# A change to a kernel

A Trainium2 kernel in Tile. Each change is traced through the code before it is run; then its result is given, and at the end why.

## The inputs

From the reference program:

~~~python
D_MODEL = 1024
BATCH = 1
SEQ = 2048
DEPTH = 1
DEC_BATCH = 8
DEC_SEQ = 4
PAST_LEN = 16384
PAGE_SIZE = 128
N_META = 16
D_MIX = D_MODEL
LRU_WIDTH = D_MIX // 2
LRU_HEADS = 8
LRU_HEAD_DIM = LRU_WIDTH // LRU_HEADS
LRU_C = 8.0
CONV_K = 4
SSD_INNER = D_MIX - LRU_WIDTH
SSD_HEAD_DIM = 64
SSD_HEADS = SSD_INNER // SSD_HEAD_DIM
SSD_GROUPS = 2
SSD_STATE = 128
SSD_CONV_DIM = SSD_INNER + 2 * SSD_GROUPS * SSD_STATE
SSD_CHUNK = 128
D_FF = 3 * D_MODEL
FFN_CONV_K = 3
P_IN = 2 * LRU_WIDTH + SSD_INNER + SSD_CONV_DIM + SSD_HEADS
EPS = 1e-6
kernel_name = "hymba_rglru_ssd_convffn_step"
_first_inputs = setup_inputs
_narrow_inputs = setup_inputs
~~~

The reference program's inputs, by name, type and shape:

~~~text
x_prompt: float32 [1, 2048, 1024]
x_sample: float32 [8, 4, 1024]
state_lru_conv: float32 [1, 8, 3, 512]
state_lru_h: float32 [1, 8, 512]
state_ssd_conv: float32 [1, 8, 3, 1024]
state_ssd: float32 [1, 8, 8, 64, 128]
state_ffn_conv: float32 [1, 8, 2, 6144]
meta_tokens: float32 [16, 1024]
norm_mix: float32 [1, 1024]
w_in: float32 [1, 1024, 2568]
lru_conv_w: float32 [1, 4, 512]
lru_conv_b: float32 [1, 512]
lru_wa: float32 [1, 8, 64, 64]
lru_ba: float32 [1, 512]
lru_wx: float32 [1, 8, 64, 64]
lru_bx: float32 [1, 512]
lru_a_param: float32 [1, 512]
lru_out_norm: float32 [1, 512]
ssd_conv_w: float32 [1, 4, 1024]
ssd_conv_b: float32 [1, 1024]
ssd_dt_bias: float32 [1, 8]
ssd_a_log: float32 [1, 8]
ssd_d: float32 [1, 8]
ssd_out_norm: float32 [1, 512]
w_out: float32 [1, 1024, 1024]
norm_ffn: float32 [1, 1024]
ffn_w_up: float32 [1, 1024, 6144]
ffn_conv_w: float32 [1, 3, 6144]
ffn_conv_b: float32 [1, 6144]
ffn_w_down: float32 [1, 3072, 1024]
norm_final: float32 [1024]
~~~

## The kernel

This version passes the check below. Parts that the changes do not touch are left out, as marked.

~~~python
import contextlib
import itertools
import math
import concourse.bass as bass
import concourse.tile as tile
from concourse import mybir
F32 = mybir.dt.float32
F32R = mybir.dt.float32r
BF16 = mybir.dt.bfloat16
AF = mybir.ActivationFunctionType
ALU = mybir.AluOpType
MUL, ADD, SUB, MAX = ALU.mult, ALU.add, ALU.subtract, ALU.max
PSUM = bass.MemoryType.PSUM
DRAM = bass.MemoryType.DRAM
P = 128
D = 1024
NS, NSS, NM = 8, 4, 16
SROWS = NS * NSS
MISC = SROWS + NM
NT = 16
EPS = 1e-6
GC1 = 0.044715
GC0 = math.sqrt(2.0 / math.pi)
PLAN_A = [["m", 0, 1], [2, 3, 4], [5, 6, 7], [8, 9, 10], [11, 12, 13], [14, 15]]
PLAN_B = [["m", 0, 1, 2, 3], [4, 5, 6, 7], [8, 9, 10, 11], [12, 13, 14, 15]]
NMAX = 384
SMALL = [("lcw", (4, 4)), ("lcb", (4,)), ("scw", (8, 4)), ("scb", (8,)), ("ba", (4,)), ("bx", (4,)), ("apar", (4,)), ("lon", (4,)), ("son", (4,)), ("dvec", (4,)), ("dtb", (8,)), ("alog", (8,)), ("st_lh", (4, 8)), ("st_lc", (4, 8, 3)), ("st_sc", (8, 8, 3)), ("w_dt", (8, 8)), ("U", (128,)), ("M1", (128,)), ("ones", (128,)), ("wa", (4, 128)), ("wx", (4, 128))]
SMALL_W = sum(math.prod(z) for _, z in SMALL)
NFMAX = 546
AHEAD = 2
START = len(PLAN_A[0])
START2 = 3 * START + 1
GT_BUFS = 2
LOADS_B1, LOADS_B, SPLITS_B = 4, 3, 3
SLOTS = {
    "first": {
        2: "dt_turn R0", 7: "seg0 decays R1", 9: "chunk20", 10: "gates0 misc0", 11: "gates1 misc1",
        12: "gates2 misc2 chunk30", 13: "chunk40 seg1 chunk21 gates3 R2", 14: "chunk31 norm0 scan lru0",
        15: "lru1 seg2 norm1 chunk41", 16: "chunk22 lru2", 17: "chunk32 lru3", 18: "chunk42 norm2 ssd0", 19: "ssd1",
        20: "ssd2 rstd0 ssd3", 22: "turn0", 23: "rstd1 turn1", 24: "turn2", 28: "turn3", 29: "turn4", 31: "turn5",
    },
    "mid": {
        1: "dt_turn", 2: "R0", 4: "decays", 6: "seg0 R1", 10: "gates0 chunk20", 11: "gates1 chunk30 seg1",
        12: "chunk40 R2 gates2", 13: "gates3 scan chunk21", 14: "chunk31 lru0", 15: "seg2 norm0 chunk41 lru1",
        16: "chunk22 norm1 lru2", 17: "lru3 chunk32", 18: "chunk42 ssd0 rstd0 norm2", 19: "ssd1", 20: "ssd2",
        21: "ssd3", 23: "rstd1 turn0", 25: "turn1 turn2", 27: "turn3", 29: "turn4", 31: "turn5",
    },
    "mid2": {
        1: "dt_turn", 2: "R0", 5: "decays", 6: "seg0 R1", 10: "chunk20 gates0", 11: "gates1 chunk30 seg1",
        12: "gates2 chunk40 R2", 13: "gates3 chunk21 scan", 14: "chunk31 lru0", 15: "seg2 lru1 chunk41 norm0",
        16: "chunk22 norm1 lru2", 17: "chunk32 lru3", 18: "chunk42 ssd0", 19: "ssd1", 20: "ssd2 rstd0", 21: "turn0",
        22: "ssd3", 23: "rstd1 turn1", 26: "turn2", 29: "turn3",
    },
    "last": {
        0: "dt_turn", 2: "R0", 5: "decays", 6: "seg0 R1", 9: "chunk20", 10: "gates0 chunk30 seg1",
        11: "gates1 chunk40", 12: "gates2 chunk21", 13: "gates3 scan chunk31", 14: "gain lru0",
        15: "chunk41 norm0 lru1", 16: "norm1 lru2", 17: "norm2 lru3", 19: "ssd0 ssd1", 20: "rstd0 ssd2",
        21: "turn0 turn1 ssd3", 22: "turn2 rstd1", 23: "turn3 turn4 norm3", 24: "turn5 norm4 turn6", 25: "turn7",
        26: "turn8", 27: "turn9",
    },
}
class Bag:
    pass
def build(tc, i, o):
    nc = tc.nc
    V, A, G, PE = nc.vector, nc.scalar, nc.gpsimd, nc.tensor
    ld = nc.sync.dma_start
    prog = []
    with contextlib.ExitStack() as es:
        es.enter_context(tc.manual_schedule(engines={mybir.EngineType.PE}))
        cp = es.enter_context(tc.tile_pool(name="const", bufs=1))
        wp = es.enter_context(tc.tile_pool(name="w", bufs=3))
        pp = es.enter_context(tc.tile_pool(name="ps", bufs=2, space=PSUM))
        hp = es.enter_context(tc.tile_pool(name="h", bufs=1))
        dp = es.enter_context(tc.tile_pool(name="scr", bufs=1, space=DRAM))
        xr = es.enter_context(tc.tile_pool(name="xr", bufs=1, side="right"))
        side = es.enter_context(contextlib.ExitStack())
        hh = side.enter_context(tc.tile_pool(name="hh", bufs=1, side="right"))
        phase = es.enter_context(contextlib.ExitStack())
        ja = phase.enter_context(tc.tile_pool(name="ja", bufs=1))
        junks = [lambda: ja.tile([P, D], BF16, name="junk", tag="junk")]
        raws = []
        def row_tile():
            return xr.tile([P, D], F32, name="x", tag="x", bufs=3)
        ident = cp.tile([P, P], F32, name="ident", tag="ident")
        gain = cp.tile([P, D], F32, name="gain", tag="gain")
        neghalf = cp.tile([P, 1], F32, name="neghalf", tag="neghalf")
        x2d = [dp.tile([P, D], F32, name=f"x2_{t}", tag=f"x2_{t}") for t in range(NT)]
        x2m = dp.tile([SROWS + 2, D], F32, name="x2_m", tag="x2_m")
        def psum(tag):
            return pp.tile([P, 512], F32, name=tag, tag=tag)
        def divide(hi, lo, raw, E=V):
            A.activation(hi, raw, AF.Copy)
            E.tensor_tensor(lo, raw, hi.bitcast(F32), op=SUB)
        class Plain:
            def __init__(self, src, room=lambda: wp.tile([P, 1024], F32, name="wraw", tag="wraw", bufs=2)):
                self.src, self.room = src, room
            def load(self):
                self.raw = self.room()
                ld(self.raw, self.src)
            def split(self, E=V):
                hi, lo = (wp.tile([P, 1024], F32R, name=nm, tag=nm) for nm in ("whi", "wlo"))
                divide(hi, lo, self.raw, E)
                self.out = hi, lo, self.raw
        def mms(ps, pairs):
            for k, (l, r) in enumerate(pairs):
                PE.matmul(ps, l, r, start=(k == 0), stop=(k == len(pairs) - 1))
        def group_mm(ps, w, h, n0, n1):
            mms(ps[:, :n1 - n0], [(w[z][:, c * P:(c + 1) * P], h[y][:, c, n0:n1])
                                  for c in range(8) for z, y in ((0, 0), (0, 1), (1, 0))])
        def tile_mm(ps, w2, yh, yl, ks, off, T, lo_last=False):
            seq = []
            for z, (wh, wl, _) in enumerate(w2):
                y = [[h[:, ks[2 * z + j], off:off + T] for h in (yh, yl)] for j in range(2)]
                w = [[h[:, j * 512:j * 512 + 512] for h in (wh, wl)] for j in range(2)]
                prs = [((y[j][0], w[j][0]), (y[j][0], w[j][1]), (y[j][1], w[j][0])) for j in range(2)]
                if lo_last:
                    prs = [(p[0], p[2]) for p in prs] + [(p[1],) for p in prs]
                seq += [m for p in prs for m in p]
            mms(ps[:T, :], seq)
        def rstd_tile():
            return hp.tile([P, 1], F32, name="rstd", tag="rstd", bufs=4)
        def sum_squares(x, rows, width, ss=None):
            if ss is None:
                ss = hp.tile([P, 1], F32, name="nss", tag="nss", bufs=4)
            A.activation(junks[-1]()[:rows, :width], x, AF.Square, accum_out=ss[:rows])
            return ss
        def rstd_of(ss, rows, width):
            r = rstd_tile()
            G.tensor_scalar(r[:rows], ss[:rows], 1.0 / width, EPS, op0=MUL, op1=ADD)
            G.tensor_tensor(r[:rows], r[:rows], neghalf[:rows], op=ALU.pow)
            return r
        class Normed:
            def __init__(self, tiles):
                self.tiles = tiles
                self.h = None
                self.x = {}
            def alloc(self):
                if self.h is None:
                    self.h = [hh.tile([P, 8, NFMAX], F32R, name=nm, tag=nm) for nm in ("hhi", "hlo")]
            def load(self, q):
                src, off, rows = self.tiles[q]
                x = self.x[q] = row_tile()
                v, load = src()
                if load:
                    ld(x[:rows], v)
                return x if load else v
            def norm(self, q, y=None):
                rows = self.tiles[q][2]
                if y is None:
                    y = self.load(q)
                x = self.x[q]
                r = rstd_of(sum_squares(y[:rows], rows, D), rows, D)
                V.scalar_tensor_tensor(x[:rows], y[:rows], r[:rows], gain[:rows], op0=MUL, op1=MUL)
            def turn(self, q, half):
                self.alloc()
                x = self.x[q]
                _, off, rows = self.tiles[q]
                hhi, hlo = self.h
                c0 = 4 * half
                ps = psum("tr")
                for c in range(4):
                    PE.transpose(ps[:, c * rows:(c + 1) * rows], x[:rows, (c0 + c) * P:(c0 + c + 1) * P],
                                 ident[:rows, :rows])
                pv = ps[:, 0:4 * rows].rearrange("p (c t) -> p c t", c=4)
                hv = hhi[:, c0:c0 + 4, off:off + rows]
                A.activation(hv, pv, AF.Copy)
                V.tensor_tensor(hlo[:, c0:c0 + 4, off:off + rows], pv, hv.bitcast(F32), op=SUB)
        class Halves:
            def __init__(self, tiles, pairs):
                self.tiles = tiles
                self.pairs = pairs
                self.h = None
                self.x = {}
            def norm(self, q):
                rows, load = self.tiles[q]
                x = self.x[q] = k.spare_row() if q == 3 else row_tile()
                y = load(x)
                r = rstd_of(sum_squares(y[:rows], rows, D), rows, D)
                V.scalar_tensor_tensor(x[:rows], y[:rows], r[:rows], gain[:rows], op0=MUL, op1=MUL)
            def turn(self, p, stage):
                if self.h is None:
                    self.h = [k.hb.tile([P, 2, 4, 256], F32R, name=f"h{z}", tag=f"h{z}") for z in range(7)]
# ... lines 184 to 192 left out
                def hi(z):
                    return self.h[z][:, 0, :, off:off + n]
                def lo(z):
                    return self.h[z][:, 1, :, off:off + n]
                def room():
                    return raws[-1]()[:, :4 * n].rearrange("p (c t) -> p c t", c=4)
                def given(z):
                    A.activation(hi(z), pv, AF.Copy)
                    V.tensor_tensor(lo(z), pv, hi(z).bitcast(F32), op=SUB)
                def own(z, raw, E=G):
                    A.activation(hi(z), raw, AF.Copy)
                    E.tensor_tensor(lo(z), raw, hi(z).bitcast(F32), op=SUB)
                if stage == 0:
                    self.t3 = room()
                    A.activation(self.t3, pv, AF.Copy)
                elif stage == 1:
                    self.t1 = room()
                    V.tensor_tensor(self.t1, self.t3, pv, op=SUB)
                    given(B11)
                elif stage == 2:
                    self.t2 = room()
                    V.tensor_tensor(self.t2, pv, self.t1, op=SUB)
                    V.tensor_tensor(self.t3, pv, self.t3, op=SUB)
                    given(B22)
                    own(T1, self.t1)
                    own(T3, self.t3)
                else:
                    t4 = room()
                    V.tensor_tensor(t4, pv, self.t2, op=SUB)
                    given(B21)
                    own(T2, self.t2)
                    own(T4, t4, V)
        def add(fn, *srcs):
            prog.append((fn, srcs))
        def weave(main, side):
            for k, (fn, srcs) in enumerate(main):
                add(fn, *srcs)
                for task in side.get(k, ()):
                    add(task)
            assert all(k < len(main) for k in side)
        k = Bag()
        for nm, v in list(locals().items()):
            if nm != "k":
                setattr(k, nm, v)
        k.tail = lambda: None
        h_b = Normed(b_tiles(k))
        phase_a(k, h_b)
        phase_b(k, h_b)
        flat = [s if hasattr(s, "load") else Plain(s) for fn, srcs in prog for s in srcs]
        loaded, split, used = 0, 0, 0
        early = sum(len(srcs) for _, srcs in prog[:k.begin_b]) + 2
        begin = contextlib.ExitStack()
        order = {mybir.EngineType.DVE, mybir.EngineType.Activation, mybir.EngineType.Pool}
        begin.enter_context(tc.manual_schedule(engines=order))
        for n, (fn, srcs) in enumerate(prog):
            if n < START:
                fn()
                continue
            if n == START2:
                begin.close()
            bound = len(flat) if n > k.begin_b else early
            b = n > k.begin_c
            while loaded < min(bound, used + len(srcs) + (LOADS_B if b else LOADS_B1 if n > k.begin_b else AHEAD)):
                flat[loaded].load()
                loaded += 1
            while split < min(bound, used + len(srcs) + (SPLITS_B if b else AHEAD if n >= START2 else 0)):
                flat[split].split(*(() if split else (G,)))
                split += 1
            ws = [z.out for z in flat[used:used + len(srcs)]]
            used += len(srcs)
            if fn is k.tail:
                end = es.enter_context(tc.manual_schedule(engines=order))
                continue
            fn(*ws)
def b_tiles(k):
    tiles, off = [], 0
    for t in PLAN_B[0]:
        rows = SROWS + 2 if t == "m" else P
        tiles.append((lambda t=t: (k.x2m if t == "m" else k.x2d[t], True), off, rows))
        off += rows
    return tiles
def b_halves(k, si):
    tiles, pairs = [], []
    for z, q in enumerate((0, 2, 1, 3)):
        def rows(x, q=q):
            k.ld(x, k.x2d[PLAN_B[si][q]])
            return x
        tiles.append((P, rows))
        if z % 2:
            pairs.append(((z - 1, 0), (z, 0), P, z // 2 * P))
    return k.Halves(tiles, pairs)
def softplus_small(k, pool, x, n):
    V, A = k.V, k.A
    def t(nm):
        return pool.tile([P, n], F32, name=nm, tag="sp_" + nm + str(n), bufs=1)
    ax, e, s, s2, p = t("ax"), t("e"), t("s"), t("s2"), t("p")
    V.scalar_tensor_tensor(ax, x, -1.0, x, op0=MUL, op1=MAX)
    A.activation(e, ax, AF.Exp, scale=-1.0)
    V.tensor_scalar(s, e, 2.0, None, op0=ADD)
    V.reciprocal(s, s)
    V.tensor_tensor(s, s, e, op=MUL)
    V.tensor_tensor(s2, s, s, op=MUL)
# ... lines 295 to 297 left out
    V.scalar_tensor_tensor(p, p, 1.0, s, op0=ADD, op1=MUL)
    V.tensor_scalar(ax, x, 0.0, None, op0=MAX)
    V.scalar_tensor_tensor(x, p, 2.0, ax, op0=MUL, op1=ADD)
G0 = 7 * NS
W0 = G0 + 3
def g7(z):
    return z[:, 0:G0].rearrange("p (b k) -> p b k", k=7)
def s4(z):
    return z.rearrange("p (b k) -> p b k", k=NSS)
def v8(z):
    return z.rearrange("p (h d) -> p h d", h=8)
def phase_a(k, h_b):
    V, A, G, PE, ld, i, o, psum, ident = k.V, k.A, k.G, k.PE, k.ld, k.i, k.o, k.psum, k.ident
    add, gain = k.add, k.gain
    c = {}
    E = Bag()
    def x_src(t):
        return i["x_misc"] if t == "m" else i["x_p"][t * P:(t + 1) * P, :]
    def columns(si):
        cols, off = [], 0
        for t in PLAN_A[si]:
            rows = MISC if t == "m" else P
            cols.append((t, off, rows))
            off += rows
        return cols, off
    norms = [k.Normed([(lambda t=t: (x_src(t), True), off, rows) for t, off, rows in columns(si)[0]])
             for si in range(len(PLAN_A))] + [h_b]
    def begin():
        rows = []
        for q in range(len(norms[0].tiles)):
            rows.append(norms[0].load(q))
            if q < 2:
                ld(*((gain, i["gmix"]) if q else (ident, i["ident"])))
        return rows
    def setup():
        ca = k.phase.enter_context(k.tc.tile_pool(name="ca", bufs=1))
        sp = k.phase.enter_context(k.tc.tile_pool(name="sa", bufs=2))
        E.ca, E.sp = ca, sp
        packed = ca.tile([P, SMALL_W], F32, name="packed", tag="packed")
        for z in (slice(0, SMALL_W - 1024), slice(SMALL_W - 1024, SMALL_W)):
            ld(packed[:, z], i["small"][:, z])
        pos = 0
        for nm, shp in SMALL:
            w = math.prod(shp)
            v = packed[:, pos:pos + w]
            if len(shp) == 2:
                v = v.rearrange("p (a b) -> p a b", a=shp[0])
            elif len(shp) == 3:
                v = v.rearrange("p (a b c) -> p a b c", a=shp[0], b=shp[1])
            c[nm] = v
            pos += w
        for nm, shp in (("Um", [MISC, MISC]), ("M1m", [MISC, MISC]), ("bmask", [MISC, 9]), ("sel", [16, 8])):
            c[nm] = ca.tile(shp, F32, name=nm, tag=nm)
            ld(c[nm], i[nm])
        for nm, shp, dt in (("wdt", [P, 8, 16], F32R), ("k2", [P, 4], F32), ("nk2", [P, 4], F32), ("hc", [P, 4], F32),
                            ("o_lc", [P, 4, 9, 3], F32), ("o_lh", [P, 4, 9], F32), ("o_sc", [P, 8, 9, 3], F32),
                            ("halo", [P, 12, 3], F32), ("M1r", [P, P], F32R), ("M1mr", [MISC, MISC], F32R)):
            c[nm] = ca.tile(shp, dt, name=nm, tag=nm)
        wdt, wraw = c["wdt"], c["w_dt"]
        V.tensor_copy(wdt[:, :, 0:8], wraw)
        V.tensor_tensor(wdt[:, :, 8:16], wraw, wdt[:, :, 0:8].bitcast(F32), op=SUB)
        V.tensor_copy(c["M1r"], c["M1"])
        V.tensor_copy(c["M1mr"], c["M1m"])
        A.activation(c["alog"], c["alog"], AF.Exp)
        V.tensor_scalar(c["alog"], c["alog"], -1.0, None, op0=MUL)
        for nm, f in (("scw", 0.5), ("scb", 0.5), ("ba", 0.5), ("bx", 0.5), ("apar", -1.0)):
# ... lines 364 to 368 left out
    x0 = []
    for q in range(len(norms[0].tiles)):
        add(lambda q=q: (q or x0.extend(begin()), norms[0].norm(q, x0[q])))
        for h in range(2 if q else 0):
            add(lambda q=q, h=h: norms[0].turn(q - 1, h))
    for h in range(2):
        add(lambda h=h: norms[0].turn(len(x0) - 1, h))
    add(setup)
    for si in range(len(PLAN_A)):
        phase_a_tile(k, E, c, si, columns(si), norms[si], norms[si + 1], x_src)
    def end():
        for nm in ("o_lc", "o_lh", "o_sc"):
            ld(o[nm], c[nm])
        ld(o["o_sp"], E.S)
    add(end)
def phase_a_tile(k, E, c, si, columns, norm, norm2, x_src):
    V, A, G, PE, ld, i, o, psum, ident = k.V, k.A, k.G, k.PE, k.ld, k.i, k.o, k.psum, k.ident
    first, last = si == 0, si == len(PLAN_A) - 1
    cols, N = columns
    nt = len(cols)
    W = (W0 + N - SROWS) if first else N + 3
    NC = W - 3
    main = []
    T_ = Bag()
    def tmp(nm, width=NMAX + 3, bufs=2, rows=P, tag=None):
        return E.sp.tile([rows, width], F32, name=nm, tag=tag or nm, bufs=bufs)
    def project(w):
        ps = psum("mm")
        k.group_mm(ps, w, norm.h, 0, N)
        return ps
    def conv(g, ps, w, b, st, st_out):
        buf = tmp("xr", bufs=2)
        if first:
            b8 = g7(buf)
            G.tensor_copy(b8[:, :, 0:3], st)
            G.memset(buf[:, G0:W0], 0.0)
            A.activation(b8[:, :, 3:7], s4(ps[:, 0:SROWS]), AF.Copy)
            A.activation(buf[:, W0:W], ps[:, SROWS:N], AF.Copy)
            G.tensor_copy(st_out[:, 0:NS, :], b8[:, :, 4:7])
        else:
            G.tensor_copy(buf[:, 0:3], c["halo"][:, g, :])
            A.activation(buf[:, 3:W], ps[:, :N], AF.Copy)
        G.tensor_copy(st_out[:, NS, :] if last else c["halo"][:, g, :], buf[:, W - 3:W])
        cv = tmp("cv", bufs=3)
        A.activation(cv[:, 3:W], buf[:, 3:W], AF.Identity, scale=w[:, 3:4], bias=b)
# ... lines 414 to 416 left out
    def dt_main():
        hhi, hlo = norm.h
        ps = psum("yy")
        for z in range(8):
            PE.matmul(ps[:16, :N], c["wdt"][:, z, :], hhi[:, z, :N], start=(z == 0), stop=False)
            PE.matmul(ps[:16, :N], c["wdt"][:, z, :], hlo[:, z, :N], start=False, stop=(z == 7))
        T_.dtT = tmp("dtT", NMAX, rows=16, tag="gq")
        A.activation(T_.dtT[:, :N], ps[:16, :N], AF.Copy)
    def dt_turn():
        dt = T_.dt = E.sp.tile([P, 3, 8], F32, name="dt", tag="dt")
# ... lines 427 to 434 left out
        T_.dtA = E.sp.tile([P, 3, 8], F32, name="dtA", tag="dtA")
        V.tensor_tensor(T_.dtA[:, :nt, :], dt[:, :nt, :], c["alog"][:, None, :].to_broadcast([P, nt, 8]), op=MUL)
        dh = E.sp.tile([P, 3, 8], F32R, name="dh", tag="dh")
        dl = E.sp.tile([P, 3, 8], F32, name="dl", tag="dl")
# ... lines 439 to 441 left out
    def masks(q):
        return (c["Um"], c["M1m"]) if cols[q][0] == "m" else (c["U"], c["M1"])
    def decays():
# ... lines 445 to 455 left out
        if first:
            T = MISC
            dm = E.sp.tile([T, 9, 8], F32, name="dtm", tag="dtm", bufs=1)
# ... lines 459 to 469 left out
    def make_R(q):
        T = cols[q][2]
        R = T_.R[q] = [E.sp.tile([P, 8 * P], F32R, name=nm, tag=nm, bufs=1) for nm in ("Rhi", "Rlo")]
        dh, dl = T_.dsp
        for r, d in zip(R, (dh, dl)):
            G.tensor_tensor(r[:T, 0:8 * T].rearrange("p (h t) -> p h t", h=8),
                            masks(q)[0][:, None, :].to_broadcast([T, 8, T]),
                            d[:T, q, :, None].to_broadcast([T, 8, T]), op=MUL)
    def seg(q):
        T = cols[q][2]
        m1 = c["M1mr"] if cols[q][0] == "m" else c["M1r"]
        L = T_.L[q] = tmp("L", 8 * P, bufs=1)
        for g in range(2):
            gs = slice(g * 4 * T, (g + 1) * 4 * T)
            ps = psum("sg")
            for z, R in enumerate(T_.R[q]):
                PE.matmul(ps[:T, 0:4 * T], m1, R[:T, gs], start=(z == 0), stop=(z == 1))
            A.activation(L[:T, gs], ps[:T, 0:4 * T], AF.Exp)
    T_.xbc = []
    def xbc_main(j):
        def fn(w):
            cv = conv(4 + j, project(w), c["scw"][:, j, :], c["scb"][:, j:j + 1], c["st_sc"][:, j], c["o_sc"][:, j])
            th = tmp("th", bufs=2)
            A.activation(th[:, 3:W], cv[:, 3:W], AF.Tanh)
            xo = tmp(f"xbc{j}", NMAX, bufs=1)
            if first:
                V.scalar_tensor_tensor(s4(xo[:, 0:SROWS]), g7(th)[:, :, 3:7], 1.0, g7(cv)[:, :, 3:7], op0=ADD, op1=MUL)
                V.scalar_tensor_tensor(xo[:, SROWS:N], th[:, W0:W], 1.0, cv[:, W0:W], op0=ADD, op1=MUL)
            else:
                V.scalar_tensor_tensor(xo[:, :N], th[:, 3:W], 1.0, cv[:, 3:W], op0=ADD, op1=MUL)
            T_.xbc.append(xo)
        return fn
    T_.q = [Bag() for _ in cols]
    def chunk2(q):
# ... lines 504 to 516 left out
        Gm = E.sp.tile([P, 2, P], F32, name="Gm", tag="Gm", bufs=1)
# ... lines 518 to 527 left out
    def gsl(g):
        return slice(256 * g, 256 * g + 256)
    def misc_blocks(b0, b1):
        t, off, T = cols[0]
        Q, xbc = T_.q[0], T_.xbc
        if b0 == 0:
            Q.psi, Q.psi2 = psum("yy"), psum("yy")
            Q.cm = []
            for g in range(2):
                cm = tmp("cm", NMAX, bufs=1, tag=f"sacc{g}").rearrange("p (b t) -> p b t", b=NS)
                Q.cm.append(cm)
                G.memset(cm, 0.0)
                for b in range(NS):
                    A.activation(cm[:, b, 4 * b:4 * b + 4], xbc[6 + g][:, off + 4 * b:off + 4 * b + 4], AF.Copy)
        for b in range(b0, b1):
            bm = tmp("bm", NMAX, rows=MISC, tag="gq")[:, 0:256]
            V.tensor_scalar(bm, Q.bt[:T], c["bmask"][:, b:b + 1], None, op0=MUL)
            psn = psum("tr")
            for g in range(2):
                PE.matmul(psn[:, gsl(g)], bm[:, g * P:(g + 1) * P], Q.xdd[:T, gsl(g)], start=True, stop=True)
            if b == NS:
                E.S = tmp("S", 512, bufs=1)
                V.tensor_copy(E.S, psn)
                continue
            s = tmp("sst", 512, bufs=3, tag="xo")
            ld(s, i["st_ss"][b])
            for g in range(2):
                PE.matmul((Q.psi2 if g else Q.psi)[:T, 0:256], Q.cm[g][:, b, :], s[:, gsl(g)],
                          start=(b == 0), stop=(b == NS - 1))
            tot = Q.etot[:, 8 * b:8 * b + 8]
            G.tensor_tensor(v8(s[:, :]), v8(s[:, :]), tot[:, :, None].to_broadcast([P, 8, 64]), op=MUL)
            V.tensor_tensor(s, s, psn, op=ADD)
            ld(o["o_ss"][b], s)
    def chunk3(q):
        t, off, T = cols[q]
        Q, xbc = T_.q[q], T_.xbc
        psy = psum("sg" if t == "m" else "yy")
        for h in range(8):
            z = (h % 2) * 64
            PE.matmul(psy[z:z + 64, h // 2 * T:(h // 2 + 1) * T], Q.xdt[:T, h * 64:(h + 1) * 64], Q.L3[:, h, :],
                      start=True, stop=True)
        if q == 0:
            T_.ys = E.sp.tile([P, 4, NMAX], F32, name="ys", tag="ys", bufs=1)
# ... lines 571 to 575 left out
        else:
            psi = psum("yy")
            for g in range(2):
                PE.matmul(psi[:T, gsl(g)], xbc[6 + g][:, off:off + T], E.S[:, gsl(g)], start=True, stop=True)
            V.tensor_tensor(v8(yt[:T]), v8(psi[:T, :]), Q.ecs[:, :, None].to_broadcast([T, 8, 64]), op=MUL)
        for j in range(4):
# ... lines 582 to 585 left out
    def chunk4(q):
        t, off, T = cols[q]
        Q, xbc = T_.q[q], T_.xbc
        if t != "m":
            psn = psum("yy")
            for g in range(2):
                PE.matmul(psn[:, gsl(g)], Q.bt[:T, g * P:(g + 1) * P], Q.xdd[:T, gsl(g)], start=True, stop=True)
            V.tensor_tensor(E.S, E.S, psn, op=ADD)
        pst = psum("tr")
# ... lines 595 to 598 left out
    T_.xc, T_.h = {}, []
    def lru_main(j):
        def fn(w):
            T_.xc[j] = conv(j, project(w), c["lcw"][:, j, :], c["lcb"][:, j:j + 1], c["st_lc"][:, j], c["o_lc"][:, j])
        return fn
    def lru_gates(j):
        if j == 0:
            T_.a4 = E.sp.tile([P, 4, NMAX + 3], F32, name="a4", tag="a4", bufs=1)
            T_.m4 = E.sp.tile([P, 4, NMAX + 3], F32, name="m4", tag="m4", bufs=1)
# ... lines 608 to 610 left out
        psa, psx = psum("sg"), psum("sg")
        PE.matmul(psa[:, :NC], c["wa"][:, j, :], xc[:, 3:W], start=True, stop=True)
        PE.matmul(psx[:, :NC], c["wx"][:, j, :], xc[:, 3:W], start=True, stop=True)
        A.activation(th[:, 3:W], psa[:, :NC], AF.Tanh, scale=0.5, bias=c["ba"][:, j:j + 1])
        A.activation(thi[:, 3:W], psx[:, :NC], AF.Tanh, scale=0.5, bias=c["bx"][:, j:j + 1])
# ... lines 616 to 619 left out
        V.scalar_tensor_tensor(m4[:, j, 3:W], thi[:, 3:W], 1.0, th[:, 3:W], op0=ADD, op1=MUL)
        T_.h.append(xi)
    def lru_scan():
        a4, m4, hc = T_.a4, T_.m4, c["hc"]
        A.activation(m4[:, :, 3:W], m4[:, :, 3:W], AF.Sqrt)
        for j in range(4):
# ... lines 626 to 636 left out
            G.tensor_copy(hc[:, j:j + 1], h[:, W - 1:W])
            if last:
                G.tensor_copy(c["o_lh"][:, j, NS:NS + 1], h[:, W - 1:W])
    def finish(part, j, y, gv):
        if part == 0 and j == 0:
            T_.y = [E.sp.tile([P, 8, NMAX], F32R, name=nm, tag=nm, bufs=1) for nm in ("yhi", "ylo")]
            T_.sacc = [tmp(f"sacc{z}", NMAX, bufs=1) for z in range(2)]
        yhi, ylo = T_.y
        sacc = T_.sacc[part]
        z = 4 * part + j
        A.activation(yhi[:, z, :N], y, AF.Identity, scale=gv[:, j:j + 1])
        V.scalar_tensor_tensor(ylo[:, z, :N], y, gv[:, j:j + 1], yhi[:, z, :N].bitcast(F32), op0=MUL, op1=SUB)
        if j == 0:
            A.activation(sacc[:, :N], y, AF.Square)
        else:
            sq = tmp("gq", NMAX)
            A.activation(sq[:, :N], y, AF.Square)
            G.tensor_tensor(sacc[:, :N], sacc[:, :N], sq[:, :N], op=ADD)
    def gate_main(j):
        def fn(w):
            ps = project(w)
            gt, sq = tmp("gt", NMAX, bufs=GT_BUFS), tmp("gq", NMAX)
            T_.gt = getattr(T_, "gt", {})
            T_.gt[j] = gt
            A.activation(gt[:, :N], ps[:, :N], AF.Copy)
            A.activation(sq[:, :N], ps[:, :N], AF.Square)
            V.scalar_tensor_tensor(sq[:, :N], sq[:, :N], 1.0 / GC1, gt[:, :N], op0=ADD, op1=MUL)
            A.activation(sq[:, :N], sq[:, :N], AF.Tanh, scale=GC0 * GC1)
            V.scalar_tensor_tensor(gt[:, :N], sq[:, :N], 1.0, gt[:, :N], op0=ADD, op1=MUL)
        return fn
    def lru_out(j):
        gt, h = T_.gt[j], T_.h[j]
        if first:
            V.scalar_tensor_tensor(s4(gt[:, 0:SROWS]), s4(gt[:, 0:SROWS]), 0.5, g7(h)[:, :, 3:7], op0=MUL, op1=MUL)
            V.scalar_tensor_tensor(gt[:, SROWS:N], gt[:, SROWS:N], 0.5, h[:, W0:W], op0=MUL, op1=MUL)
        else:
            V.scalar_tensor_tensor(gt[:, :N], gt[:, :N], 0.5, h[:, 3:W], op0=MUL, op1=MUL)
        finish(0, j, gt[:, :N], c["lon"])
    def z_main(j):
        def fn(w):
            ps = project(w)
            gt, sq = tmp("gt", NMAX, bufs=GT_BUFS), tmp("gq", NMAX)
            T_.gt[j] = gt
            A.activation(gt[:, :N], ps[:, :N], AF.Copy)
            A.activation(sq[:, :N], ps[:, :N], AF.Tanh, scale=0.5)
            V.scalar_tensor_tensor(gt[:, :N], sq[:, :N], 1.0, gt[:, :N], op0=ADD, op1=MUL)
        return fn
    def ssd_out(j):
        y = T_.ys[:, j, :N]
        V.scalar_tensor_tensor(y, T_.gt[j][:, :N], 0.5, y, op0=MUL, op1=MUL)
        finish(1, j, y, c["son"])
    T_.rs = {}
    def out_rstd(part):
        ps = psum("yy")
        for q, (t, off, T) in enumerate(cols):
            PE.matmul(ps[:T, q:q + 1], T_.sacc[part][:, off:off + T], c["ones"][:, 0:1], start=True, stop=True)
        for q, (t, off, T) in enumerate(cols):
            r = T_.rs[part, q] = k.hp.tile([P, 1], F32, name="ors", tag="ors", bufs=8)
            V.tensor_scalar(r[:T], ps[:T, q:q + 1], 1.0 / 512, EPS, op0=MUL, op1=ADD)
            G.tensor_tensor(r[:T], r[:T], k.neghalf[:T], op=ALU.pow)
    T_.xo = {}
    def out_main(half, part, q):
        hcol = slice(half * 512, half * 512 + 512)
        def fn(*w):
            t, off, T = cols[q]
            if w:
                T_.w2 = w
            if part == 0:
                x = T_.xo[q] = tmp("xo", 512, bufs=3)
                ld(x[:T], x_src(t)[:, hcol])
            ps = psum("mm")
            k.tile_mm(ps, T_.w2, T_.y[0], T_.y[1], range(4 * part, 4 * part + 4), off, T)
            x = T_.xo[q]
            V.scalar_tensor_tensor(x[:T], ps[:T, :], T_.rs[part, q][:T], x[:T], op0=MUL, op1=ADD)
            if part == 1:
                if t == "m":
                    ld(k.x2m[0:SROWS, hcol], x[0:SROWS, :])
                    ld(k.x2m[SROWS:SROWS + 2, hcol], x[MISC - 2:MISC, :])
                else:
                    ld(k.x2d[t][:, hcol], x)
        return fn
    for j in range(8):
        main.append((xbc_main(j), (i["w_in"][12 + j],)))
    main.insert(int(first), (dt_main, ()))
    for j in range(4):
        main.append((lru_main(j), (i["w_in"][j],)))
    for j in range(4):
        main.append((gate_main(j), (i["w_in"][4 + j],)))
    for j in range(4):
        main.append((z_main(j), (i["w_in"][8 + j],)))
    for half in range(2):
        for part in range(2):
            for q in range(nt):
                main.append((out_main(half, part, q), () if q else tuple(i["w_out"][half, part, z] for z in range(2))))
    S = SLOTS["first" if first else "last" if last else "mid2" if len(norm2.tiles) < 3 else "mid"]
    nn = len(norm2.tiles)
    tasks = {"dt_turn": dt_turn, "decays": decays, "scan": lru_scan}
    for p in range(2):
        tasks[f"rstd{p}"] = lambda p=p: out_rstd(p)
    for q in range(nt):
        for nm, fn in (("R", make_R), ("seg", seg), ("chunk2", chunk2), ("chunk3", chunk3), ("chunk4", chunk4)):
            tasks[f"{nm}{q}"] = lambda q=q, fn=fn: fn(q)
    for j in range(4):
        for nm, fn in (("gates", lru_gates), ("lru", lru_out), ("ssd", ssd_out)):
            tasks[f"{nm}{j}"] = lambda j=j, fn=fn: fn(j)
    if first:
        for z in range(3):
            tasks[f"misc{z}"] = lambda z=z: misc_blocks(3 * z, 3 * z + 3)
    if last:
        tasks["gain"] = lambda: ld(k.gain, i["gffn"])
    for q in range(nn):
        tasks[f"norm{q}"] = lambda q=q: norm2.norm(q)
        for h in range(2):
            tasks[f"turn{2 * q + h}"] = lambda q=q, h=h: norm2.turn(q, h)
    side = {slot: [tasks.pop(nm) for nm in names.split()] for slot, names in S.items()}
    assert not tasks
    k.weave(main, side)
F0 = 6 * NS
UW = F0 + 2 + 512
NB = 4
NBLK = 24 // NB
def phase_b(k, h_b):
    V, A, G, PE, ld, i, o, psum = k.V, k.A, k.G, k.PE, k.ld, k.i, k.o, k.psum
    c = {}
    E = Bag()
    def setup():
        k.phase.close()
        cb = k.phase.enter_context(k.tc.tile_pool(name="cb", bufs=1))
        E.sp = k.phase.enter_context(k.tc.tile_pool(name="sb", bufs=2))
        for nm, shp in (("fcw", [P, 48, 3]), ("fcb", [P, 48]), ("sel4", [P, SROWS])):
            c[nm] = cb.tile(shp, F32, name=nm, tag=nm)
            ld(c[nm], i[nm])
        c["o_fc"] = cb.tile([P, 48, 9, 2], F32, name="o_fc", tag="o_fc")
        ld(c["o_fc"][:, :, 0:NS, :], i["st_fc"])
        turn = itertools.count()
        k.raws.append(lambda: tmp("cu"[next(turn) % 2], UW, CB)[:, :512])
        k.spare_row = lambda: tmp("wraw2", D, 2)
        k.junks.append(lambda: tmp("c", UW, CB).bitcast(BF16))
    CB, PARTS = 3, 7
    def tmp(nm, width, bufs):
        return E.sp.tile([P, width], F32, name=nm, tag=nm, bufs=bufs)
    k.begin_b = len(k.prog)
    k.add(setup)
    kept = {kk: [k.dp.tile([P, 2, 512], F32, name=f"wk{kk}_{z}", tag=f"wk{kk}_{z}") for z in range(4)]
            for kk in range(24)}
    def E_tile(nm, n, bufs):
        return E.sp.tile([P, 2, n], F32R, name=nm, tag=nm, bufs=bufs)
    class Value:
        late = True
        def __init__(self, kk):
            self.kk = kk
        def load(self):
            self.raw = tmp("wraw2", 1024, 2)
            ld(self.raw[:, 512:1024], i["w_up"][24 + self.kk, :, 512:1024])
        def split(self, E=V):
            hl = self.out = E_tile("ws", 512, PARTS)
            k.divide(hl[:, 0], hl[:, 1], self.raw[:, 512:1024], E)
    class Kept:
        late = True
        def __init__(self, kk, z):
            self.kk, self.z = kk, z
        def load(self):
            self.out = E_tile("ws", 512, PARTS)
            ld(self.out.bitcast(F32), kept[self.kk][self.z])
        def split(self, E=V):
            pass
    class Sums:
        def __init__(self, kk):
            room = {} if not kk else {"room": k.row_tile}
            self.kk = kk
            self.parts = []
            self.g = k.Plain(i["w_up"][kk], **room)
            self.v = k.Plain(i["w_up"][24 + kk], **({"room": lambda: tmp("wraw2", D, 2)} if kk else {}))
        def add(self):
            g0, g1, v0, v1 = (x.raw[:, y:y + 512] for x in (self.g, self.v) for y in (0, 512))
            G.tensor_tensor(v1, v0, v1, op=ADD)
            G.tensor_tensor(v0, g0, v0, op=SUB)
            G.tensor_tensor(g0, v1, g0, op=SUB)
            G.tensor_tensor(g1, g1, g0, op=SUB)
            self.raw = g0, v0, v1, g1
        def part(self, z):
            hl = E_tile("ws", 512, PARTS)
            k.divide(hl[:, 0], hl[:, 1], self.raw[z])
            self.parts.append(hl)
        def keep(self):
            for z in range(4):
                ld(kept[self.kk][z], self.parts[z].bitcast(F32))
    S = []
    for si in range(len(PLAN_B)):
        t = Bag()
        t.si, t.first = si, si == 0
        t.N = NFMAX if t.first else 256
        t.u0 = F0 if t.first else 0
        t.W = t.u0 + 2 + 512
        t.qs = PLAN_B[si]
        t.acc, t.p, t.pm, t.ss = {}, {}, {}, {}
        t.banks = itertools.cycle(("sg", "tr") if t.first else ("sg",))
        t.norm = h_b if t.first else b_halves(k, si)
        S.append(t)
    def load_acc(t, q):
        z = "m" if q == "m" else [z for z in t.qs if z != "m"][q]
        if z == "m":
            x = tmp("wraw2", D, 2)
            ld(x[:SROWS], k.x2m[0:SROWS])
        else:
            x = tmp("acc", D, 5)
            ld(x, k.x2d[z])
        t.acc[q] = (z, x)
    def product(t, wts, z):
        ps = psum(next(banks))
        h = t.norm.h[z]
        k.mms(ps[:, :256], [(wts[y1][:, n * P:(n + 1) * P], h[:, y2, n, :])
                            for n in range(4) for y1, y2 in ((0, 0), (0, 1), (1, 0))])
        return ps[:, :256]
    def halves(w, y):
        return [w[z][:, y * 512:(y + 1) * 512] for z in range(2)]
    B11, B21, B22, T4, T1, T2, T3 = range(7)
    def put(u, half, ps, s):
        V.tensor_tensor(u[:, 2 + 256 * half:258 + 256 * half], s, ps, op=ADD)
    def whole(t, g, tag, w):
        u = tmp("u", UW, 3)
        u6 = u[:, 0:F0].rearrange("p (b k) -> p b k", k=6)
        for n0, n1 in ((0, 274), (274, NFMAX)):
            ps = psum(tag)
            k.group_mm(ps, w, t.norm.h, n0, n1)
            if n0 == 0:
                A.activation(u6[:, :, 2:6], s4(ps[:, 0:SROWS]), AF.Copy)
                A.activation(u[:, F0:F0 + n1 - SROWS], ps[:, SROWS:n1], AF.Copy)
            else:
                A.activation(u[:, F0 + n0 - SROWS:t.W], ps[:, :n1 - n0], AF.Copy)
        return conv(t, g, u)
    def whole_g(t, kk):
        def fn(w):
            t.cg = whole(t, kk, "mm", w)
            A.activation(t.cg[:, 2:t.W], t.cg[:, 2:t.W], AF.Gelu_apprx_tanh)
        return fn
    def whole_v(t, kk):
        def fn(w):
            join(t, kk, t.cg, whole(t, 24 + kk, "yy", w))
        return fn
    def join(t, kk, cg, cv):
        W = t.W
        ph = t.p[kk] = E_tile("ph", 512, 6)
        if t.first:
            t.pm[kk] = tmp("pm", SROWS, 6)
            def v6(z):
                return z[:, 0:F0].rearrange("p (b k) -> p b k", k=6)[:, :, 2:6]
            V.tensor_tensor(s4(t.pm[kk]), v6(cg), v6(cv), op=MUL)
        p = cv[:, t.u0 + 2:W]
        V.tensor_tensor(p, cg[:, t.u0 + 2:W], p, op=MUL)
        k.divide(ph[:, 0], ph[:, 1], p)
    banks = itertools.cycle(("mm", "tr", "yy"))
    def first_part(t, kk):
        def fn(w):
            q = t.cur = Bag()
            q.kk = kk
            ps = product(t, halves(w, 0), B11)
            q.s1 = tmp("s1", 256, 1)
            A.activation(q.s1, ps, AF.Copy)
            ps = product(t, halves(w, 1), B21)
            q.ug = tmp("u", UW, 3)
            put(q.ug, 0, ps, q.s1)
        return fn
# ... lines 900 to 914 left out
    def third_part(t, kk):
        def fn():
            q = t.prev
            put(q.uv, 0, product(t, (q.v[:, 0], q.v[:, 1]), T4), q.s3)
            cv = conv(t, 24 + kk, q.uv)
            put(q.ug, 1, product(t, (q.w4[:, 0], q.w4[:, 1]), B22), q.s2)
            cg = conv(t, kk, q.ug)
            A.activation(cg[:, 2:t.W], cg[:, 2:t.W], AF.Gelu_apprx_tanh)
            join(t, kk, cg, cv)
        return fn
# ... lines 925 to 938 left out
    def down_mms(t, b, q, js, ps):
        first, last = js[0] == 0, js[-1] == NB - 1
        seq = []
        for j in js:
            y = [t.p[b * NB + j][:, z2, q * P:(q + 1) * P] for z2 in range(2)]
            wh, wl = (t.w2[j // 2][z2][:, j % 2 * 512:j % 2 * 512 + 512] for z2 in range(2))
            seq += [(y[0], wh), (y[0], wl), (y[1], wh)]
        for n, (l, r) in enumerate(seq):
            PE.matmul(ps, l, r, start=first and n == 0, stop=last and n == len(seq) - 1)
    def down_add(t, b, half, q, ps):
        xv = t.acc[q][1][:, half * 512:half * 512 + 512]
        V.tensor_tensor(xv, xv, ps, op=ADD)
        if b == NBLK - 1:
            t.ss[q, half] = k.sum_squares(xv, P, 512, t.sums[:, 2 * q + half:2 * q + half + 1])
    def down(t, b, half, q):
        def fn(*w):
            if w:
                t.w2 = w
            ps = psum(next(t.banks))
            if q == "m":
                samples(t, b, half, ps)
                return
            down_mms(t, b, q, range(NB), ps)
            down_add(t, b, half, q, ps)
        return fn
    def down_all(t, b):
        def early(*w):
            t.w2 = w
            t.open = [psum(("mm", "yy")[q % 2]) for q in range(4)]
            for q in range(4):
                down_mms(t, b, q, range(NB - 1), t.open[q])
        def late(q):
            down_mms(t, b, q, [NB - 1], t.open[q])
            down_add(t, b, 0, q, t.open[q])
        return [(early, tuple(i["w_down"][0, b * NB // 2 + y] for y in range(NB // 2))),
                (down(t, b, 0, "m"), ())] + [(lambda q=q: late(q), ()) for q in range(4)]
    def store(t, q):
        z, x = t.acc[q]
        rows = SROWS if z == "m" else P
        ss = [t.ss[q, h] for h in range(2)]
        r = k.rstd_tile()
        G.tensor_scalar(r[:rows], ss[0][:rows], 1.0 / D, EPS, op0=MUL, op1=ADD)
        G.tensor_scalar(r[:rows], ss[1][:rows], 1.0 / D, r[:rows], op0=MUL, op1=ADD)
        G.tensor_tensor(r[:rows], r[:rows], k.neghalf[:rows], op=ALU.pow)
        dst = o["y_s"] if z == "m" else o["y_p"][z * P:(z + 1) * P, :]
        for h in range(2):
            hs = slice(h * 512, h * 512 + 512)
            V.scalar_tensor_tensor(x[:rows, hs], x[:rows, hs], r[:rows], k.gain[:rows, hs], op0=MUL, op1=MUL)
            ld(dst[:, hs], x[:rows, hs])
    def samples(t, b, half, ps):
        hs = slice(half * 512, half * 512 + 512)
        for j in range(NB):
# ... lines 991 to 998 left out
        if b == NBLK - 1 and half == 1:
            load_acc(t, "m")
            x = t.acc["m"][1]
            for h in range(2):
# ... lines 1003 to 1006 left out
                t.ss["m", h] = k.sum_squares(x[:SROWS, hs], SROWS, 512, t.sums[:, 8 + h:9 + h])
    def downs(t, b, half, **room):
        r = []
        for n, q in enumerate((["m"] if t.first else []) + [0, 1, 2, 3]):
            r.append((down(t, b, half, q), () if n else tuple(
                k.Plain(i["w_down"][half, b * NB // 2 + y], **room) for y in range(NB // 2))))
        return r
    add = k.add
    def due(kk, b0):
        r = [(b, half) for b in range(NBLK - 2) for half in range(2) if kk == NB * b + b0 + half]
        return r + [(NBLK - 2, 0)] * (kk == 21)
    def accs(t):
        t.sums = k.hp.tile([P, 10], F32, name="sums", tag="sums", bufs=2)
        for q in range(4):
            load_acc(t, q)
    def first_super_tile(t):
# ... lines 1023 to 1044 left out
        def end():
            k.side.close()
            t.banks = itertools.cycle(("sg", "mm", "yy"))
            k.hb = k.es.enter_context(k.tc.tile_pool(name="hb", bufs=1, side="right", reuse_waits="tile"))
# ... lines 1049 to 1069 left out
        last = t is S[-1]
# ... lines 1071 to 1079 left out
            def ring():
                return E_tile("ws", 512, PARTS).bitcast(F32).rearrange("p a b -> p (a b)")
# ... lines 1082 to 1084 left out
        side = {}
# ... lines 1086 to 1091 left out
        for n, (fn, srcs) in enumerate(rest):
# ... lines 1093 to 1106 left out
OUTS = {
# ... lines 1108 to 1110 left out
def layout(inp):
# ... lines 1112 to 1115 left out
    def chan(v, g):
        return v.reshape((g, P) + v.shape[1:]).swapaxes(0, 1)
    a["x_p"] = inp["x_prompt"][0]
    a["x_misc"] = np.concatenate([inp["x_sample"].reshape(SROWS, D), inp["meta_tokens"]], 0)
    w_in = inp["w_in"][0]
# ... lines 1121 to 1142 left out
    for nm, w in (("wa", inp["lru_wa"][0]), ("wx", inp["lru_wx"][0])):
# ... lines 1144 to 1159 left out
    same = (blk[:, None] == blk[None, :]).astype(f)
# ... lines 1161 to 1163 left out
    a["sel"] = np.tile(np.eye(8, dtype=f), (2, 1))
    a["sel4"] = np.tile(np.eye(SROWS, dtype=f), (P // SROWS, 1))
# ... lines 1166 to 1169 left out
    def seq(z, k):
        z = np.asarray(z).reshape(P, -1, 9, k).transpose(2, 3, 1, 0).reshape(9, k, -1)
        return z[NS][None, None], z[:NS][None]
# ... lines 1173 to 1181 left out
def kernel(**inputs):
    import concourse.bacc as _bacc
    from concourse.bass_utils import run_bass_kernel_spmd as _run
    arrays = layout(inputs)
    nc = _bacc.Bacc("TRN2", target_bir_lowering=False, num_devices=1)
    i = {k: nc.dram_tensor("in_" + k, a.shape, mybir.dt.from_np(a.dtype), kind="ExternalInput").ap()
         for k, a in arrays.items()}
    o = {k: nc.dram_tensor("out_" + k, s, F32, kind="ExternalOutput").ap() for k, s in OUTS.items()}
    with tile.TileContext(nc) as tc:
        build(tc, i, o)
    r = _run(nc, [{"in_" + k: a for k, a in arrays.items()}], core_ids=[0]).results[0]
    return unlayout({k: r["out_" + k] for k in OUTS})
~~~

## The check

Each version is built for the chip and then run in the instruction-level simulator with its race detector on. The run must end, and the outputs must be finite and agree with the reference within bounds. A version can fail by a data race, a semaphore race, a deadlock, NaN or inf, wrong values, a read of memory that it has not written, or a refusal by the build. The simulator fills memory that was never written with NaN and refuses most reads of bytes that still belong to an earlier tile. Tile gives a tile its slot at its first write; tiles of one tag take their slots in the order in which the code first writes them, while other ready work may be reordered; a deadlock over slots is found when the kernel is built.

## Change 1, to the kernel above

~~~diff
--- before.py
+++ after.py
@@ -31,7 +31,7 @@
 START = len(PLAN_A[0])
 START2 = 3 * START + 1
 GT_BUFS = 2
-LOADS_B1, LOADS_B, SPLITS_B = 4, 3, 3
+LOADS_B1, LOADS_B, SPLITS_B, KEPT_AHEAD = 4, 3, 3, 4
 SLOTS = {
     "first": {
         2: "dt_turn R0", 7: "seg0 decays R1", 9: "chunk20", 10: "gates0 misc0", 11: "gates1 misc1",
@@ -54,7 +54,7 @@
     "last": {
         0: "dt_turn", 2: "R0", 5: "decays", 6: "seg0 R1", 9: "chunk20", 10: "gates0 chunk30 seg1",
         11: "gates1 chunk40", 12: "gates2 chunk21", 13: "gates3 scan chunk31", 14: "gain lru0",
-        15: "chunk41 norm0 lru1", 16: "norm1 lru2", 17: "norm2 lru3", 19: "ssd0 ssd1", 20: "rstd0 ssd2",
+        15: "chunk41 norm0 lru1", 16: "norm1 lru2", 17: "norm2 lru3", 19: "ssd0 ssd1", 20: "rstd0 ssd2 swap",
         21: "turn0 turn1 ssd3", 22: "turn2 rstd1", 23: "turn3 turn4 norm3", 24: "turn5 norm4 turn6", 25: "turn7",
         26: "turn8", 27: "turn9",
     },
@@ -75,7 +75,7 @@
         dp = es.enter_context(tc.tile_pool(name="scr", bufs=1, space=DRAM))
         xr = es.enter_context(tc.tile_pool(name="xr", bufs=1, side="right"))
         side = es.enter_context(contextlib.ExitStack())
-        hh = side.enter_context(tc.tile_pool(name="hh", bufs=1, side="right"))
+        pa = side.enter_context(tc.tile_pool(name="pa", bufs=1, side="right"))
         phase = es.enter_context(contextlib.ExitStack())
         ja = phase.enter_context(tc.tile_pool(name="ja", bufs=1))
         junks = [lambda: ja.tile([P, D], BF16, name="junk", tag="junk")]
@@ -102,6 +102,37 @@
                 hi, lo = (wp.tile([P, 1024], F32R, name=nm, tag=nm) for nm in ("whi", "wlo"))
                 divide(hi, lo, self.raw, E)
                 self.out = hi, lo, self.raw
+        kept, late = {}, []
+        class Kept:
+            rooms = itertools.cycle("wwwxr")
+            def __init__(self, key, src):
+                self.key, self.plain = key, Plain(src)
+                self.ahead = KEPT_AHEAD
+            def load(self):
+                if self.key not in kept:
+                    kept[self.key] = [dp.tile([P, 1024], F32, name=f"{nm}_{self.key}", tag=f"{nm}_{self.key}")
+                                      for nm in ("khi", "klo")]
+                    self.plain.load()
+                    return
+                room = next(self.rooms)
+                if room == "w":
+                    parts = [wp.tile([P, 1024], F32R, name=nm, tag=nm) for nm in ("whi", "wlo")]
+                elif room == "x":
+                    parts = [pa.tile([P, 1024], F32R, name=nm, tag=nm) for nm in ("xhi", "xlo")]
+                else:
+                    parts = [wp.tile([P, 1024], F32, name="wraw", tag="wraw", bufs=2).bitcast(F32R) for z in range(2)]
+                for part, src in zip(parts, kept[self.key]):
+                    ld(part.bitcast(F32), src)
+                self.out = (*parts, None)
+            def split(self, E=V):
+                self.plain.split(E)
+                self.out = self.plain.out
+                store()
+                late.extend((z, part.bitcast(F32)) for z, part in zip(kept[self.key], self.out))
+        def store():
+            for dst, src in late:
+                A.dma_start(dst, src)
+            late.clear()
         def mms(ps, pairs):
             for k, (l, r) in enumerate(pairs):
                 PE.matmul(ps, l, r, start=(k == 0), stop=(k == len(pairs) - 1))
@@ -131,13 +162,15 @@
             G.tensor_tensor(r[:rows], r[:rows], neghalf[:rows], op=ALU.pow)
             return r
         class Normed:
-            def __init__(self, tiles):
+            def __init__(self, tiles, last=False):
                 self.tiles = tiles
+                self.last = last
                 self.h = None
                 self.x = {}
             def alloc(self):
                 if self.h is None:
-                    self.h = [hh.tile([P, 8, NFMAX], F32R, name=nm, tag=nm) for nm in ("hhi", "hlo")]
+                    pool, n = (k.hh, NFMAX) if self.last else (pa, NMAX)
+                    self.h = [pool.tile([P, 8, n], F32R, name=nm, tag=nm) for nm in ("hhi", "hlo")]
             def load(self, q):
                 src, off, rows = self.tiles[q]
                 x = self.x[q] = row_tile()
@@ -235,7 +268,7 @@
             if nm != "k":
                 setattr(k, nm, v)
         k.tail = lambda: None
-        h_b = Normed(b_tiles(k))
+        h_b = Normed(b_tiles(k), True)
         phase_a(k, h_b)
         phase_b(k, h_b)
         flat = [s if hasattr(s, "load") else Plain(s) for fn, srcs in prog for s in srcs]
@@ -252,10 +285,17 @@
                 begin.close()
             bound = len(flat) if n > k.begin_b else early
             b = n > k.begin_c
-            while loaded < min(bound, used + len(srcs) + (LOADS_B if b else LOADS_B1 if n > k.begin_b else AHEAD)):
+            while loaded < bound:
+                ahead = LOADS_B if b else LOADS_B1 if n > k.begin_b else getattr(flat[loaded], "ahead", AHEAD)
+                if loaded >= used + len(srcs) + (ahead if n >= START2 else AHEAD):
+                    break
+                if getattr(flat[loaded], "key", None) in kept:
+                    if split < loaded:
+                        break
+                    split += 1
                 flat[loaded].load()
                 loaded += 1
-            while split < min(bound, used + len(srcs) + (SPLITS_B if b else AHEAD if n >= START2 else 0)):
+            while split < min(loaded, used + len(srcs) + (SPLITS_B if b else AHEAD if n >= START2 else 0)):
                 flat[split].split(*(() if split else (G,)))
                 split += 1
             ws = [z.out for z in flat[used:used + len(srcs)]]
@@ -708,22 +748,25 @@
             k.tile_mm(ps, T_.w2, T_.y[0], T_.y[1], range(4 * part, 4 * part + 4), off, T)
             x = T_.xo[q]
             V.scalar_tensor_tensor(x[:T], ps[:T, :], T_.rs[part, q][:T], x[:T], op0=MUL, op1=ADD)
+            k.store()
             if part == 1:
                 if t == "m":
-                    ld(k.x2m[0:SROWS, hcol], x[0:SROWS, :])
-                    ld(k.x2m[SROWS:SROWS + 2, hcol], x[MISC - 2:MISC, :])
+                    k.late.append((k.x2m[0:SROWS, hcol], x[0:SROWS, :]))
+                    k.late.append((k.x2m[SROWS:SROWS + 2, hcol], x[MISC - 2:MISC, :]))
                 else:
-                    ld(k.x2d[t][:, hcol], x)
+                    k.late.append((k.x2d[t][:, hcol], x))
+            if half == 1 and part == 1 and q == nt - 1:
+                k.store()
         return fn
     for j in range(8):
-        main.append((xbc_main(j), (i["w_in"][12 + j],)))
+        main.append((xbc_main(j), (k.Kept(12 + j, i["w_in"][12 + j]),)))
     main.insert(int(first), (dt_main, ()))
     for j in range(4):
-        main.append((lru_main(j), (i["w_in"][j],)))
+        main.append((lru_main(j), (k.Kept(j, i["w_in"][j]),)))
     for j in range(4):
-        main.append((gate_main(j), (i["w_in"][4 + j],)))
+        main.append((gate_main(j), (k.Kept(4 + j, i["w_in"][4 + j]),)))
     for j in range(4):
-        main.append((z_main(j), (i["w_in"][8 + j],)))
+        main.append((z_main(j), (k.Kept(8 + j, i["w_in"][8 + j]),)))
     for half in range(2):
         for part in range(2):
             for q in range(nt):
@@ -743,6 +786,10 @@
         for z in range(3):
             tasks[f"misc{z}"] = lambda z=z: misc_blocks(3 * z, 3 * z + 3)
     if last:
+        def swap():
+            k.side.close()
+            k.hh = k.side.enter_context(k.tc.tile_pool(name="hh", bufs=1, side="right", reuse_waits="tile"))
+        tasks["swap"] = swap
         tasks["gain"] = lambda: ld(k.gain, i["gffn"])
     for q in range(nn):
         tasks[f"norm{q}"] = lambda q=q: norm2.norm(q)
~~~

### Trace

1. The hunks, in order.
   - `KEPT_AHEAD = 4` is a new constant.
   - SLOTS "last" gains "swap" at 20.
   - Pool `hh` becomes `pa`, on the right side.
   - New `Kept`, `kept`, `late` and `store` touch DRAM tags `khi_*`/`klo_*` and SBUF tags whi, wlo, xhi, xlo, wraw.
   - `Normed` takes `last`; hhi/hlo are NMAX wide in `pa`, or NFMAX wide in `k.hh`.
   - The load/split loop is rewritten.
   - `out_main` stores move to `late`, flushed on the ACT queue.
   - The w_in sources become `k.Kept`.
   - `swap` closes `side` and opens `hh` with `reuse_waits="tile"`.

2. Flat numbering. Each super tile has 16 Kept (8 xbc, 4 lru, 4 gate, 4 z) and 8 w_out Plains (4 pairs). Super tile 0 is flats 0..23 and super tile 1 is 24..47. In super tile 0 every key is new, so `load` registers it and calls `self.plain.load()`, and `split` makes hi/lo. From flat 24 on, keys are found in `kept`, so `load` sets `out` itself and the loop does `split += 1`.

3. Can `ws` hit an object without `out`? The new break `if split < loaded` could stop loading early.
   - At half 1 part 0 q0: used=20, len=2, loaded=22, split=22. Flats 22 and 23 load (22, 23 < 24). Flat 24 has ahead 4 (24 < 26), but split=22, so it breaks. Splits then run to min(24, 24)=24.
   - Next call (q1): used=22, len=0. Flat 24: split=24, load, split=25. Flat 25 likewise. 26 >= 26 stops.
   - Half 1 part 1 q0: used=22, len=2, so flats 26 and 27 load.
   - In super tile 1 flat 24 is consumed with loaded=28 or more.

   The last super tile has nt=2, so a q1 call still exists. Phase B sources have no `key` (its own Kept has `kk`), so `None in kept` is false; there loads 4 or 3 ahead cover splits 2 or 3 ahead under `min(loaded, ...)`. Every source has its `out` in time.

4. Is tag order safe against a slot deadlock? A Kept in room "w" first writes whi/wlo at load, a Plain at split. The condition split == loaded before a Kept load makes whi order equal flat order. wraw order is load order, also flat order. PE consumes in flat order under its manual schedule. A Plain's raw waits for earlier raws, which wait for earlier splits or, for room "r", an earlier group_mm. Each wait points to a lower flat, so no cycle forms. Five consecutive Kepts (current plus 4) occupy w, w, w, x, r: three whi/wlo pairs, one xhi/xlo pair, two wraw. That equals the buffers, and 80 Kept loads keep the cycle's phase exact.

5. First trip: at n=10 flats 0..4 load while wraw has two slots, and splits 0..2 follow in code. Loads 2..4 wait for splits 0..2, which need no later load. DVE, ACT and Pool leave manual order at `n == START2`: nine norm/turn entries plus setup give n=10, and `begin.close()` precedes the loop body. Splits can therefore proceed.

6. Is a deferred weight store late for its slot? Flat z's store is issued in flat z+1's `split`; with three slots, flat z+3 reuses the slot, so it closes for 0..14. Flat 15 differs: flats 16 and 17 are Plain and do not store. At the first out_main (used=16, len=2) flats 18 and 19 split before `fn`, and 18 takes 15's slot; `k.store()` for 15 comes inside `fn`. The release of 15 covers every accessor, that DMA included, so 18's write waits for it. The DMA needs only 15's hi and lo, not 18 or the matmul beside it, and ACT is no longer under manual order, so it can be placed first. PE's out_main(0,0,0) uses flats 16 and 17 only. No cycle.

7. Who writes `khi`/`klo` before they are read? Key 12 (flat 0) is stored in flat 1's split; key 11 (flat 15) at the first out_main. The earliest kept read, flat 24, is traced at half 1 part 0 q1. All writes precede reads in the trace, and the DRAM tiles come from `dp`, so Tile tracks them. The store is on ACT and the load on SP; the Trainium skill says only the completion semaphore orders two DMAs, and Tile emits that wait for the RAW.

8. Operands. `zip(kept[...], self.out)` stops at two, leaving raw out. DMA sides are both F32 [128,1024]. `wraw` bitcast to F32R holds the already split bits, and group_mm reads only w[0] and w[1], never the None. ACT-issued plain DMA is HWDGE, and no cast occurs.

9. Output stores. half0 part1 q0's x2 store is flushed at q1's call, q2's at half 1 part 0 q0; the final condition flushes the rest. xo has 3 slots: half 1 q0 needs half 0 q0's slot, whose store is already traced. q1 and q2 follow likewise. x2 rows 0..3 and m, read by norm0..4 in the last super tile, were flushed in earlier super tiles.

10. Pool `pa` and swap. hhi+hlo: 2×8×384×4 = 24576 bytes; xhi+xlo: 8192; sum 32768, below the former 2×8×546×4 = 34944. Widths: 48+128+128=304 and at most 384 fit NMAX. `hh` later takes 34944, the room it had before, and `pa` is closed by then. In "last", dt_main is 0, xbc 1..8, lru 9..12, gate 13..16, z 17..20, so slot 20 follows the last project and all Kept loads. turn0 at 21 calls `alloc`, and `k.hh` exists. `reuse_waits="tile"`, already used for hb, makes its writes wait for pa's tiles. The reopened ExitStack is closed again by phase B's `end`.

11. Left out: parts of setup, turn, first_super_tile and others; none of the printed new accesses depends on them. The riskiest access is flat 15's late store against flat 18's slot. It closes by the tile release covering that DMA and by `begin.close()` leaving ACT free. No fault was found, so the version is expected to pass, the residual risk being slot scheduling.

Verdict before the run: it passes the check (chance of passing: 82 in 100).

### Result

The version passed the check. It also gave the right result on a Trainium2 chip.

## Why change 1 passed

A near version deadlocked:

~~~text
DeadlockException: Deadlock detected!
Tile xhi_2368 (needed by I-2370, InstDMACopy from kernel.py::126) is waiting for a slot of tag 'xhi' (without tag= or offset=, a tile's tag is its name) of pool 'pa' (bufs=1); all of that tag's slots are held by xhi_2078.
Tile xlo_2369 (needed by I-2371, InstDMACopy from kernel.py::126) is waiting for a slot of tag 'xlo' (without tag= or offset=, a tile's tag is its name) of pool 'pa' (bufs=1); all of that tag's slots are held by xlo_2079.
[cut]
~~~

From that version to this one:

~~~diff
--- before.py
+++ after.py
@@ -122,11 +122,8 @@
                 else:
                     parts = [wp.tile([P, 1024], F32, name="wraw", tag="wraw", bufs=2).bitcast(F32R) for z in range(2)]
-                self.plain = None
                 for part, src in zip(parts, kept[self.key]):
                     ld(part.bitcast(F32), src)
                 self.out = (*parts, None)
             def split(self, E=V):
-                if self.plain is None:
-                    return
                 self.plain.split(E)
                 self.out = self.plain.out
@@ -293,7 +290,11 @@
                 if loaded >= used + len(srcs) + (ahead if n >= START2 else AHEAD):
                     break
+                if getattr(flat[loaded], "key", None) in kept:
+                    if split < loaded:
+                        break
+                    split += 1
                 flat[loaded].load()
                 loaded += 1
-            while split < min(bound, used + len(srcs) + (SPLITS_B if b else AHEAD if n >= START2 else 0)):
+            while split < min(loaded, used + len(srcs) + (SPLITS_B if b else AHEAD if n >= START2 else 0)):
                 flat[split].split(*(() if split else (G,)))
                 split += 1
~~~

The easiest place to break is the seam where `Kept` loads follow `w_out` Plains. A stored `Kept` takes its `whi`/`wlo` slot at load, while a Plain takes it at `split`, and tiles of one tag are first written in code order. At half 1 part 0 q0, `used=24` (20 `Kept` and four Plains), two sources are taken, and flats 26 and 27 have just loaded with `split=26`. The lines `if split < loaded:` and `break` hold flat 28 until both have split, so slot order stays the order in which PE consumes.

The near version lacks them. Flats 28 and 29 load first, so the order becomes 24, 25, 28, 29, 26, 27 over three slots. Flat 27 then needs the slot of 28 or 29, yet PE must run `out_main` on 26 and 27 before the `xbc_main` that frees 28. The message names only the tail: `xhi_2368` waits on `xhi_2078`, likely the next and the first "x" room, whose readers stand behind the blocked PE order. The rule comes from the check's text and the code; the message shows only the wait.

`split < min(loaded, ...)` keeps a split from passing a load that the break holds back; at this seam both limits are 28, so the break alone changes the order.

The trace in hindsight. The forecast was right. Steps 3 and 4 decided it: "split=22, so it breaks" and "whi order equal flat order" are the true reason.

Step 2 is false in "16 Kept": 8 + 4 + 4 + 4 is 20, as the slots in step 10 show, so a super tile has 28 flats, super tile 0 is flats 0..27 and super tile 1 is 28..55. The flat numbers and the values of `used`, `loaded` and `split` at the `w_out` seams in steps 3, 6, 7 and 11 are therefore four too low: flat 15 there is 19 and flat 24 is 28. The order that these steps argue is unchanged by the shift.

Step 5 is false in "at n=10 flats 0..4 load". At n=3, `used=0` with `AHEAD` 2 already loads flats 0 and 1; at n=10 only 2..4 load. Its conclusion stands.

The recount agrees for 24576, 8192, 32768 and 34944 bytes, and for slot 20 after the last `project`. Step 4's 80 stored loads are false: five super tiles reload 20 each, which is 100, still a whole number of the five-room cycle. The result settles the doubt over the late store of the last first-time `Kept`, flat 19 (step 6's flat 15), and the slot scheduling risk left open in step 11. No step rested on left-out lines.

To carry over. When a prefetch makes some sources take a tag's slot at load and others at a later split, list the first writes of that tag in code order at each seam between the two kinds, and compare them with the order in which the engine consumes them.
